# A change to a kernel

A Trainium2 kernel in Tile. Each change is traced through the code before it is run; then its result is given, and at the end why.

## The inputs

From the reference program:

~~~python
D_MODEL = 2048
BATCH = 1
SEQ = 256
DEPTH = 2
GRID_W = 64
HEAD_DIM = 128
N_MIX_HEADS = 12
N_KV_HEADS = 4
N_MEM_HEADS = 4
N_MEM = 256
NA_WIN_H = 8
NA_WIN_W = 16
Q_BLOCK = 128
D_FF = 4 * D_MODEL
ROPE_THETA = 10000.0
EPS = 1e-6
N_MIXERS = 2
N_A_LAYERS = (DEPTH + 1) // N_MIXERS
N_B_LAYERS = DEPTH // N_MIXERS
MIX_WIDTH = N_MIX_HEADS * HEAD_DIM
KV_WIDTH = N_KV_HEADS * HEAD_DIM
MEM_WIDTH = N_MEM_HEADS * HEAD_DIM
A_IN_WIDTH = 3 * MIX_WIDTH + MEM_WIDTH
B_IN_WIDTH = MIX_WIDTH + 2 * KV_WIDTH + MEM_WIDTH
CAT_WIDTH = MIX_WIDTH + MEM_WIDTH
kernel_name = "hybrid_natten_axialgqa_encoder"
_drawn_inputs = setup_inputs
def setup_inputs(seed: int = 0) -> dict:
    key = jax.random.key(seed)
    ks = jax.random.split(key, 16)
    f32 = jnp.float32
    def dense(k, shape, fan_in):
        return jax.random.normal(k, shape, f32) * (fan_in ** -0.5)
    def gain(k, shape):
        return 1.0 + 0.02 * jax.random.normal(k, shape, f32)
    return {
        "x": jax.random.normal(ks[0], (BATCH, SEQ, D_MODEL), f32),
        "mem": jax.random.normal(ks[1], (BATCH, N_MEM, D_MODEL), f32),
        "mem_norm": gain(ks[2], (D_MODEL,)),
        "attn_norm": gain(ks[3], (DEPTH, D_MODEL)),
        "mlp_norm": gain(ks[4], (DEPTH, D_MODEL)),
        "a_w_in": dense(ks[5], (N_A_LAYERS, D_MODEL, A_IN_WIDTH), D_MODEL),
        "a_rpb": 0.1 * jax.random.normal(ks[6], (N_A_LAYERS, N_MIX_HEADS, 2 * NA_WIN_H - 1, 2 * NA_WIN_W - 1), f32),
        "b_w_in": dense(ks[7], (N_B_LAYERS, D_MODEL, B_IN_WIDTH), D_MODEL),
        "b_q_norm": gain(ks[8], (N_B_LAYERS, HEAD_DIM)),
        "b_k_norm": gain(ks[9], (N_B_LAYERS, HEAD_DIM)),
        "w_mem_kv": dense(ks[10], (DEPTH, D_MODEL, 2 * MEM_WIDTH), D_MODEL),
        "w_o": dense(ks[11], (DEPTH, CAT_WIDTH, D_MODEL), CAT_WIDTH),
        "w_up": dense(ks[12], (DEPTH, D_MODEL, D_FF), D_MODEL),
        "w_down": dense(ks[13], (DEPTH, D_FF, D_MODEL), D_FF),
        "final_norm": gain(ks[14], (D_MODEL,)),
    }
def setup_inputs(seed=0):
    import zlib
    import numpy as np
    out = dict(_drawn_inputs(seed))
    spreads = {}
    factors = {'mem_norm': 8.0,
     'attn_norm': 7.34,
     'a_rpb': 3.061,
     'b_q_norm': 8.0,
     'b_k_norm': 8.0,
     'final_norm': 2.789}
    for name, (base, spread) in spreads.items():
        noise = np.random.default_rng([zlib.crc32(name.encode()), seed]).standard_normal(out[name].shape)
        drawn = base * np.exp(spread * noise) if base else spread * noise
        out[name] = __import__('jax').numpy.asarray(drawn.astype(out[name].dtype))
    for name, factor in factors.items():
        out[name] = (out[name] * factor).astype(out[name].dtype)
    return out
~~~

## The kernel

This version passes the check below.

~~~python
import math
from contextlib import ExitStack
import numpy as np
import concourse.bass as bass
import concourse.tile as tile
from concourse import mybir
from concourse._compat import with_exitstack
F32 = mybir.dt.float32
F32R = mybir.dt.float32r
AF = mybir.ActivationFunctionType
ALU = mybir.AluOpType
AX = mybir.AxisListType
P = 128
D = 2048
SEQ = 256
NT = SEQ // P
KT = D // P
DFF = 8192
HD = 128
NH = 12
NKV = 4
NMH = 4
GRID_W = 64
WIN_H, WIN_W = 8, 16
ROWS = SEQ // GRID_W
THETA = 10000.0
EPS = 1e-6
SCALE = HD**-0.5
CH = 2048
HALF = CH // 2
PARTS = 4
MASKED = -1e30
C_COS = 0
C_SIN = C_COS + NT * HD
C_QN = C_SIN + NT * HD
C_KN = C_QN + HD
C_END = C_KN + HD
XW = KT * SEQ
G_MEM, G_A0, G_A1, G_M0, G_M1 = range(5)
BJ = ROWS + 2
class Work:
    def __init__(self, kind, src, acts, first, begins, last, start, done):
        self.kind, self.src, self.acts = kind, src, acts
        self.first, self.begins, self.last, self.start, self.done = first, begins, last, start, done
@with_exitstack
def encoder_kernel(ctx: ExitStack, tc: tile.TileContext, t: dict, out: bass.AP):
    nc = tc.nc
    const = ctx.enter_context(tc.tile_pool(name="const", bufs=1))
    wpool = ctx.enter_context(tc.tile_pool(name="wpool", bufs=1))
    big = ctx.enter_context(tc.tile_pool(name="big", bufs=2))
    keep = ctx.enter_context(tc.tile_pool(name="keep", bufs=1))
    work = ctx.enter_context(tc.tile_pool(name="work", bufs=2))
    small = ctx.enter_context(tc.tile_pool(name="small", bufs=3))
    ps_acc = ctx.enter_context(tc.tile_pool(name="ps_acc", bufs=4, space=bass.MemoryType.PSUM))
    ps_att = ctx.enter_context(tc.tile_pool(name="ps_att", bufs=4, space=bass.MemoryType.PSUM))
    gains = const.tile([P, 5 * KT], F32, name="gains")
    nc.sync.dma_start(gains, t["gains"])
    h = keep.tile([P, NT, D], F32, name="h")
    mem0 = h.rearrange("p a b -> p (a b)")
    raws = [wpool.tile([P, CH], F32, tag="raw", bufs=3, name=f"raw{c}") for c in range(2)]
    for j in range(8):
        s = slice(j * 512, (j + 1) * 512)
        nc.sync.dma_start(mem0[:, s], t["memT"][:, s])
        if j % 2 == 0:
            s = slice(j * 256, (j + 2) * 256)
            for c in range(2):
                nc.sync.dma_start(raws[c][:, s], t["w_km0"][c][:, s])
    ident = const.tile([P, P], F32, name="ident")
    ones = work.tile([P, P], F32, tag="pT", name="ones")
    nc.gpsimd.memset(ones, 1.0)
    mhalf = const.tile([P, 8], F32, name="mhalf")
    nc.gpsimd.memset(mhalf, -0.5)
    warm = const.tile([P, 1], F32, name="warm")
    nc.scalar.activation(warm, mhalf[:, :1], AF.Exp)
    def gain(which, k):
        return gains[:, which * KT + k : which * KT + k + 1]
    box: dict = {}
    plan: list[Work] = []
    halves = []
    state = {"prep": 0, "tick": 0}
    pending: list = []
    LOOK = 3
    def new_half(i):
        hi = wpool.tile([P, HALF], F32R, tag="hi", bufs=4, name=f"hi{i}")
        lo = wpool.tile([P, HALF], F32R, tag="lo", bufs=4, name=f"lo{i}")
        halves.append((hi, lo))
        return hi, lo
    def prep_to(n):
        while state["prep"] < min(n, 2 * len(plan)):
            i = state["prep"]
            c, hf = divmod(i, 2)
            if hf == 0:
                raw = wpool.tile([P, CH], F32, tag="raw", bufs=3, name=f"raw{c}")
                nc.sync.dma_start(raw, plan[c].src)
                state["raw"] = raw
            split(*new_half(i), state["raw"][:, hf * HALF : (hf + 1) * HALF])
            state["prep"] += 1
    pin = tc.keep_in_program_order
    def later(n, fn, *args):
        pending.append((state["tick"] + n, fn, args))
    def tick():
        state["tick"] += 1
        while True:
            due = [x for x in pending if x[0] <= state["tick"]]
            if not due:
                return
            pending.remove(due[0])
            due[0][1](*due[0][2])
    def m_products(w, hf, i, hi, lo, keep_order=False):
        acts = w.acts()
        for j in range(2):
            k = w.first + hf * 2 + j
            s = slice(j * 512, (j + 1) * 512)
            ah = acts[:, k, i * P : (i + 1) * P]
            al = acts[:, k, SEQ + i * P : SEQ + (i + 1) * P]
            st, sp = w.begins and hf == 0 and j == 0, w.last and hf == 1 and j == 1
            first = nc.tensor.matmul(w.ps[i], ah, hi[:, s], start=st, stop=False)
            if keep_order:
                pin(first)
            nc.tensor.matmul(w.ps[i], ah, lo[:, s], start=False, stop=False)
            nc.tensor.matmul(w.ps[i], al, hi[:, s], start=False, stop=sp)
    def s_products(w, k0, nk, hi, lo):
        acts, ps = w.acts(), w.ps
        for j in range(nk):
            k = k0 + j
            s = slice(j * P, (j + 1) * P)
            nc.tensor.matmul(ps, hi[:, s], acts[:, k, :], start=k == 0, stop=False)
            nc.tensor.matmul(ps[:, SEQ:], lo[:, s], acts[:, k, :SEQ], start=False, stop=k == KT - 1)
    def begin():
        box["memT"] = big.tile([P, KT, 512], F32R, tag="big", name="memT0")
        tiles = {}
        for w in plan[:2]:
            w.start(w)
        for q in range(4):
            for k in range(4 * q, 4 * q + 4):
                split_pair(box["memT"], mem0[:, k * SEQ : (k + 1) * SEQ], G_MEM, k)
                if k % 4 == 0:
                    for c, w in enumerate(plan[:2]):
                        if q % 2 == 0:
                            tiles[c] = new_half(2 * c + q // 2)
                        s = slice(q % 2 * 512, q % 2 * 512 + 512)
                        split(*(x[:, s] for x in tiles[c]), raws[c][:, q * 512 : (q + 1) * 512])
            for c, w in enumerate(plan[:2]):
                s = slice(q % 2 * 512, q % 2 * 512 + 512)
                s_products(w, 4 * q, 4, *(x[:, s] for x in tiles[c]))
        halves[:] = [None] * 4
        state["prep"] = 4
        for w in plan[:2]:
            w.done(w)
        for i in range(4):
            tick()
            prep_to(min(5 + i, 4 + LOOK))
    def run_plan():
        begin()
        n = 4
        for w in plan[2:-2]:
            w.start(w)
            for hf in range(2):
                prep_to(n + LOOK)
                hi, lo = halves[n]
                halves[n] = None
                if w.kind == "S":
                    s_products(w, hf * (KT // 2), KT // 2, hi, lo)
                else:
                    for i in range(NT):
                        m_products(w, hf, i, hi, lo)
                n += 1
                if hf == 1 and w.last:
                    w.done(w)
                tick()
        for i in range(NT):
            for c, w in enumerate(plan[-2:]):
                w.start(w)
                for hf in range(2):
                    m = n + 2 * c + hf
                    prep_to(m + LOOK)
                    m_products(w, hf, i, *halves[m], keep_order=True)
            plan[-1].done(plan[-1], i)
            tick()
    def add_s(src, acts, done):
        def start(w):
            w.ps = ps_acc.tile([P, 512], F32, tag="acc", name="ps_s")
        plan.append(Work("S", src, acts, 0, True, True, start, done))
    def add_m(srcs, acts, done):
        add_ms([(srcs, done)], acts, [(0, c) for c in range(len(srcs))])
    def add_ms(blocks, acts, order):
        ps = {}
        for n, (b, c) in enumerate(order):
            begins = all(o[0] != b for o in order[:n])
            def start(w, b=b, begins=begins):
                if begins:
                    ps[b] = [ps_acc.tile([P, 512], F32, tag="acc", name="ps_m") for _ in range(NT)]
                w.ps = ps[b]
            last = all(o[0] != b for o in order[n + 1 :])
            plan.append(Work("M", blocks[b][0][c], acts, c * 4, begins, last, start, blocks[b][1]))
    def split(dst_hi, dst_lo, src):
        nc.scalar.activation(dst_hi, src, AF.Copy)
        nc.vector.tensor_tensor(dst_lo, src, dst_hi.bitcast(F32), op=ALU.subtract)
    def rstd_of(ss, n, name):
        w = ss.shape[-1]
        v = small.tile([P, w], F32, tag="rs_v", name=f"{name}_v")
        nc.vector.tensor_scalar(v, ss, 1.0 / n, EPS, op0=ALU.mult, op1=ALU.add)
        r = small.tile([P, w], F32, tag="rs_r", name=f"{name}_r")
        nc.gpsimd.tensor_tensor(r, v, mhalf[:, :w], op=ALU.pow)
        return r
    def transposed(dst, srcs, ks, which):
        for a in range(0, len(ks), 2):
            pt = ps_att.tile([P, 2, SEQ], F32, tag="att", name="pt_n")
            for b, k in enumerate(ks[a : a + 2]):
                for i in range(NT):
                    nc.tensor.transpose(pt[:, b, i * P : (i + 1) * P], srcs[i][:, k * P : (k + 1) * P], ident)
            for b, k in enumerate(ks[a : a + 2]):
                split_pair(dst, pt[:, b, :], which, k)
    def split_pair(dst, src, which, k):
        g = gain(which, k)
        nc.scalar.activation(dst[:, k, :SEQ], src, AF.Copy, scale=g)
        nc.vector.scalar_tensor_tensor(dst[:, k, SEQ:], src, g, dst[:, k, :SEQ].bitcast(F32),
                                       op0=ALU.mult, op1=ALU.subtract)
    def along_free(r, res):
        dg = work.tile([P, NT, P], F32, tag="sc", bufs=3, name="diag")
        for i in range(NT):
            nc.vector.tensor_scalar(dg[:, i, :], ident, r[:, i : i + 1], None, op0=ALU.mult)
        pt = ps_att.tile([P, 512], F32, tag="att", name="pt_r")
        nc.tensor.matmul(pt[:, :SEQ], ones, dg.rearrange("p a b -> p (a b)"), start=True, stop=True)
        nc.vector.tensor_copy(res, pt[:, :SEQ])
    def summed(ps, name, row=None, factor=1.0):
        a = work.tile([P, SEQ], F32, tag="sum_a", name=f"{name}_a")
        nc.scalar.activation(a, ps[:, SEQ:], AF.Copy)
        s = work.tile([P, SEQ], F32, tag="sum_s", name=f"{name}_s")
        nc.vector.tensor_tensor(s, ps[:, :SEQ], a, op=ALU.add)
        if row is not None:
            nc.vector.scalar_tensor_tensor(s, s, factor, row, op0=ALU.mult, op1=ALU.mult)
        return s
    def attend(qT, kT, bias=None):
        sc_ps = ps_att.tile([P, NT, SEQ], F32, tag="att", name="sc_ps")
        for s in range(NT):
            i = NT - 1 - s
            qh, ql = qT[:, i * P : (i + 1) * P], qT[:, SEQ + i * P : SEQ + (i + 1) * P]
            nc.tensor.matmul(sc_ps[:, s, :], qh, kT[:, :SEQ], start=True, stop=False)
            nc.tensor.matmul(sc_ps[:, s, :], qh, kT[:, SEQ:], start=False, stop=False)
            nc.tensor.matmul(sc_ps[:, s, :], ql, kT[:, :SEQ], start=False, stop=True)
        sc = work.tile([P, NT, SEQ], F32, tag="sc", bufs=3, name="sc")
        nm = small.tile([P, NT], F32, tag="nm", name="nm")
        sm = small.tile([P, NT], F32, tag="sm", name="sm")
        if bias is not None:
            over = bass.AP(tensor=bias.tensor, offset=bias.offset,
                           ap=[bias.ap[0], [2 * GRID_W, NT], [1, SEQ]])
            nc.vector.tensor_tensor(sc, sc_ps, over, op=ALU.add)
        src = sc_ps if bias is None else sc
        nc.vector.tensor_reduce(nm, src, axis=AX.X, op=ALU.max, negate=True)
        for s in range(NT):
            nc.scalar.activation(sc[:, s, :], src[:, s, :], AF.Exp, bias=nm[:, s : s + 1],
                                 accum_out=sm[:, s : s + 1])
        rs = small.tile([P, NT], F32, tag="rs", name="rs")
        nc.vector.reciprocal(rs, sm)
        for s in range(NT):
            nc.vector.tensor_scalar(sc[:, s, :], sc[:, s, :], rs[:, s : s + 1], None, op0=ALU.mult)
        return sc
    def attend2(sc):
        pt = ps_att.tile([P, NT, SEQ], F32, tag="att", name="pt_a")
        for s in range(NT):
            i = NT - 1 - s
            for k in range(NT):
                nc.tensor.transpose(pt[:, k, i * P : (i + 1) * P], sc[:, s, k * P : (k + 1) * P], ident)
        pT = work.tile([P, 2, NT, SEQ], F32R, tag="pT", name="pT")
        split(pT[:, 0], pT[:, 1], pt)
        return pT
    def attend3(pT, v, head, cat):
        av = ps_att.tile([P, 512], F32, tag="att", name="av")
        for k in range(NT):
            nc.tensor.matmul(av[:, :SEQ], v(0, k), pT[:, 0, k, :], start=k == 0, stop=False)
            nc.tensor.matmul(av[:, :SEQ], v(0, k), pT[:, 1, k, :], start=False, stop=False)
            nc.tensor.matmul(av[:, :SEQ], v(1, k), pT[:, 0, k, :], start=False, stop=k == NT - 1)
        split(cat[:, head, :SEQ], cat[:, head, SEQ:], av[:, :SEQ])
    def attention(jobs, at, gap=1, lag=1):
        def step(n, job, prev):
            qT, kT, bias, v, head, cat = job
            if n == 0:
                res = attend(qT, kT, bias)
            elif n == 1:
                res = attend2(prev)
            else:
                return attend3(prev, v, head, cat)
            results[n, head] = res
        results = {}
        for t in range(len(jobs) + 2):
            for n in range(3):
                if 0 <= t - n < len(jobs):
                    j = t - n
                    later(at + gap * j + lag * n,
                          lambda n=n, job=jobs[j]: step(n, job, results.get((n - 1, job[4]))))
    ssq = [keep.tile([P, NT, 4], F32, name=f"ssq{i}") for i in range(4)]
    def get(name):
        return lambda: box[name]
    def keys(name):
        return keep.tile([P, NMH, 512], F32R, tag="keys", name=name)
    def values(pool, tag, name):
        return pool.tile([P, 2, NT, 512], F32R, tag=tag, name=name)
    def head_of(v, hd):
        return lambda part, kt: v[:, part, kt, hd * HD : (hd + 1) * HD]
    def put_values(v, ps, scale):
        for i in range(NT):
            r = scale[:, i : i + 1]
            nc.scalar.activation(v[:, 0, i, :], ps[i], AF.Copy, scale=r)
            nc.vector.scalar_tensor_tensor(v[:, 1, i, :], ps[i], r, v[:, 0, i, :].bitcast(F32),
                                           op0=ALU.mult, op1=ALU.subtract)
    def km_done(layer, hd):
        def f(w):
            if layer == 0:
                later((5, 5, 1, 1)[hd], put, w)
            else:
                put(w)
        def put(w):
            if hd == 0:
                box["km"] = keys("km")
            s = summed(w.ps, "km", box["mem_row"])
            split(box["km"][:, hd, :SEQ], box["km"][:, hd, SEQ:], s)
        return f
    def vm_done(w):
        box["vm"] = values(keep, "values", "vm")
        put_values(box["vm"], w.ps, box["mem_col"])
    def add_mem(layer):
        for hd in range(NMH):
            add_s(t[f"w_km{layer}"][hd], get("memT"), km_done(layer, hd))
        add_m([t[f"w_vm{layer}"][c] for c in range(4)], get("memT"), vm_done)
    mem_sq = work.tile([P, 512], F32, tag="b_o", bufs=3, name="mem_sq")
    def mem_squares(j):
        m = mem0[:, j * 512 : (j + 1) * 512]
        if j == 0:
            pin(nc.scalar.activation(mem_sq, m, AF.Square))
        else:
            y = work.tile([P, 512], F32, tag="b_y", name="mem_y")
            pin(nc.scalar.activation(y, m, AF.Square))
            nc.vector.tensor_tensor(mem_sq, mem_sq, y, op=ALU.add)
    def mem_stats():
        pt = ps_att.tile([P, 512], F32, tag="att", name="pt_m")
        for i in range(NT):
            for b in range(2):
                nc.tensor.matmul(pt[:, i : i + 1], mem_sq[:, b * SEQ + i * P : b * SEQ + (i + 1) * P], ones[:, :1],
                                 start=b == 0, stop=b == 1)
        box["mem_col"] = keep.tile([P, NT], F32, name="mem_col")
        nc.vector.tensor_copy(box["mem_col"], rstd_of(pt[:, :NT], D, "mem"))
        box["mem_row"] = keep.tile([P, SEQ], F32, name="mem_row")
        along_free(box["mem_col"], box["mem_row"])
    def mem_again(j):
        if j == 0:
            box["memT"] = big.tile([P, KT, 512], F32R, tag="big", name="memT1")
        m = work.tile([P, 2, SEQ], F32, tag="sc", bufs=3, name="mem_p")
        nc.sync.dma_start(m, t["memT"][:, j * 512 : (j + 1) * 512].rearrange("p (a b) -> p a b", a=2))
        for b in range(2):
            split_pair(box["memT"], m[:, b, :], G_MEM, 2 * j + b)
    def x_load():
        for i in range(NT):
            pin(nc.sync.dma_start(h[:, i, :], t["x"][i * P : (i + 1) * P, :]))
        box["xT"] = []
        for a in range(2):
            y = work.tile([P, 8, SEQ], F32, tag="l4", name="xT")
            pin(nc.sync.dma_start(y.rearrange("p a b -> p (a b)"), t["xT"][:, a * XW // 2 : (a + 1) * XW // 2]))
            box["xT"].append(y)
    def x_stats():
        ss = small.tile([P, NT], F32, tag="ss0", name="x_ss")
        for i in range(NT):
            for b in range(4):
                sq = work.tile([P, 512], F32, tag="b_y2", name="sq")
                nc.scalar.activation(sq, h[:, i, b * 512 : (b + 1) * 512], AF.Square, accum_out=ssq[0][:, i, b : b + 1])
        nc.vector.tensor_reduce(ss, ssq[0], axis=AX.X, op=ALU.add)
        box["x_col"] = keep.tile([P, NT], F32, name="x_col")
        nc.vector.tensor_copy(box["x_col"], rstd_of(ss, D, "x"))
        box["x_row"] = keep.tile([P, SEQ], F32, name="x_row")
        along_free(box["x_col"], box["x_row"])
    def x_norm(j):
        if j == 0:
            box["nT"] = big.tile([P, KT, 512], F32R, tag="big", name="nT0")
        for k in (2 * j, 2 * j + 1):
            split_pair(box["nT"], box["xT"][k // 8][:, k % 8, :], G_A0, k)
    add_mem(0)
    GH = 4
    def a_v_done(g):
        def f(w):
            box["v", g] = values(work, "l4", "va")
            put_values(box["v", g], w.ps, box["x_col"])
        return f
    def a_q_done(hd):
        def f(w):
            q = work.tile([P, 512], F32R, tag="b_y", name="qT")
            s = summed(w.ps, "q", box["x_row"], SCALE)
            split(q[:, :SEQ], q[:, SEQ:], s)
            box["q", hd] = q
        return f
    def a_k_done(hd):
        def f(w):
            k = work.tile([P, 512], F32R, tag="b_y2", name="kT")
            s = summed(w.ps, "k", box["x_row"])
            split(k[:, :SEQ], k[:, SEQ:], s)
            b = work.tile([P, BJ * GRID_W], F32, tag="b_o", bufs=3, name="bias")
            nc.sync.dma_start(b, t["bias"][hd])
            attention([(box.pop(("q", hd)), k, b, head_of(box["v", hd // GH], hd % GH), hd, box["cat"])], 1)
        return f
    def a_qm_done(hd):
        def f(w):
            if hd == 0:
                box["cat"] = big.tile([P, KT, 512], F32R, tag="big", name="cat0")
            q = work.tile([P, 512], F32R, tag="b_y", name="qmT")
            s = summed(w.ps, "qm", box["x_row"], SCALE)
            split(q[:, :SEQ], q[:, SEQ:], s)
            attention([(q, box["km"][:, hd, :], None, head_of(box["vm"], hd), NH + hd, box["cat"])], 1)
        return f
    for hd in range(NMH):
        add_s(t["w_aqm"][hd], get("nT"), a_qm_done(hd))
    for g in range(NH // GH):
        add_m([t["w_av"][g * 4 + c] for c in range(4)], get("nT"), a_v_done(g))
        for hd in range(g * GH, (g + 1) * GH):
            add_s(t["w_aq"][hd], get("nT"), a_q_done(hd))
            add_s(t["w_ak"][hd], get("nT"), a_k_done(hd))
    def sum_squares(which, i, nb):
        sq = work.tile([P, 512], F32, tag="b_y2", name="sq")
        nc.scalar.activation(sq, h[:, i, nb * 512 : (nb + 1) * 512], AF.Square,
                             accum_out=ssq[which][:, i, nb : nb + 1])
    def total(which):
        s = small.tile([P, NT], F32, tag="ss0", name="ss_t")
        nc.vector.tensor_reduce(s, ssq[which], axis=AX.X, op=ALU.add)
        return s
    def o_done(layer, nb):
        def f(w):
            which = 2 * layer
            for i in range(NT):
                hs = h[:, i, nb * 512 : (nb + 1) * 512]
                nc.vector.tensor_tensor(hs, w.ps[i], hs, op=ALU.add)
                sum_squares(which, i, nb)
            if nb == 0:
                box["hT"] = big.tile([P, KT, 512], F32R, tag="big", name=f"hT{layer}")
            later(1, transposed, box["hT"], [h[:, i, :] for i in range(NT)],
                  list(range(nb * 4, nb * 4 + 4)), (G_M0, G_M1)[layer])
            if nb == 3:
                def inv():
                    v = small.tile([P, NT], F32, tag="rs_v", name="mlp_v")
                    nc.vector.tensor_scalar(v, total(which), 1.0 / D, EPS, op0=ALU.mult, op1=ALU.add)
                    box["inv"] = keep.tile([P, NT], F32, tag="inv", name="inv")
                    nc.vector.reciprocal(box["inv"], v)
                later(2, inv)
        return f
    def up_done(layer, part, m):
        def f(w):
            if m == 0 and part == 0:
                box["h1"] = big.tile([P, KT, 512], F32R, tag="big", name=f"h1_{layer}")
            h1 = box["h1"]
            s = summed(w.ps, "up")
            r = work.tile([P, SEQ], F32, tag="pT", name="relu2")
            nc.vector.scalar_tensor_tensor(r, s, 0.0, s, op0=ALU.max, op1=ALU.mult)
            split(h1[:, m, :SEQ], h1[:, m, SEQ:], r)
            if part == PARTS - 1 and m == KT - 1:
                if layer == 0:
                    for j in range(8):
                        later(2 + 3 * j, mem_again, j)
                else:
                    later(2, load_gf)
        return f
    def load_gf():
        box["gf"] = big.tile([P, D], F32, tag="big", name="gf")
        nc.sync.dma_start(box["gf"], bass.AP(tensor=t["gf"].tensor, offset=t["gf"].offset, ap=[[0, P], [1, D]]))
    def times_gf(nb):
        s = slice(nb * 512, (nb + 1) * 512)
        for i in range(NT):
            nc.vector.tensor_tensor(h[:, i, s], h[:, i, s], box["gf"][:, s], op=ALU.mult)
    def down_done(layer, part, nb):
        def f(w):
            for i in range(NT):
                hs = h[:, i, nb * 512 : (nb + 1) * 512]
                nc.vector.scalar_tensor_tensor(hs, w.ps[i], box["inv"][:, i : i + 1], hs,
                                               op0=ALU.mult, op1=ALU.add)
            if part == PARTS - 1:
                for i in range(NT):
                    sum_squares(2 * layer + 1, i, nb)
                if layer == 1:
                    later(1, times_gf, nb)
                elif nb == 3:
                    def f2():
                        box["nT"] = big.tile([P, KT, 512], F32R, tag="big", name="nT1")
                        box["rstd"] = keep.tile([P, NT], F32, name="rstd1")
                        nc.vector.tensor_copy(box["rstd"], rstd_of(total(1), D, "n1"))
                    later(1, f2)
                    later(3, rope_load)
                    for b in range(4):
                        later(2 + 2 * b, lambda b=b: transposed(box["nT"], [h[:, i, :] for i in range(NT)],
                                                                list(range(b * 4, b * 4 + 4)), G_A1))
        return f
    def finish(w, i):
        last = slice(D - 512, D)
        hs = h[:, i, last]
        nc.vector.scalar_tensor_tensor(hs, w.ps[i], box["inv"][:, i : i + 1], hs, op0=ALU.mult, op1=ALU.add)
        sum_squares(3, i, 3)
        s = small.tile([P, 1], F32, tag="ss0", name="ss_f")
        nc.vector.tensor_reduce(s, ssq[3][:, i, :], axis=AX.X, op=ALU.add)
        r = rstd_of(s, D, "fin")
        nc.vector.scalar_tensor_tensor(hs, hs, r, box["gf"][:, last], op0=ALU.mult, op1=ALU.mult)
        for a in range(3):
            p = h[:, i, a * 512 : (a + 1) * 512]
            if a == 2:
                nc.vector.tensor_scalar(p, p, r, None, op0=ALU.mult)
            else:
                nc.scalar.activation(p, p, AF.Copy, scale=r)
        for a in (0, 3, 2, 1):
            c = slice(a * 512, (a + 1) * 512)
            (nc.sync if a > 1 else nc.scalar).dma_start(out[i * P : (i + 1) * P, c], h[:, i, c])
    def add_tail(layer):
        first, second, third, late = 3, 0, 1, 2
        for n in (0, 2):
            if n:
                order = [(b, c) for b in range(2) for c in range(4)]
            else:
                order = [(b, c) for b in range(2) for c in (first, second)]
                order += [(b, c) for c in (third, late) for b in range(2)]
            add_ms([([t[f"w_o{layer}"][nb * 4 + c] for c in range(4)], o_done(layer, nb)) for nb in (n, n + 1)],
                   get("cat"), order)
        for part in range(PARTS):
            for m in range(KT):
                add_s(t[f"w_up{layer}"][part * KT + m], get("hT"), up_done(layer, part, m))
            for nb in range(4):
                add_m([t[f"w_down{layer}"][(part * 4 + nb) * 4 + c] for c in range(4)], get("h1"),
                      finish if layer == 1 and part == PARTS - 1 and nb == 3 else down_done(layer, part, nb))
    add_tail(0)
    def rope_tables(name, c, factor=1.0):
        cst = box["cst"]
        g = cst[:, c : c + HD]
        cg = keep.tile([P, NT, HD], F32, tag="cos", name=f"cos_{name}")
        sg = keep.tile([P, NT, HD], F32, tag="sin", name=f"sin_{name}")
        gs = g.rearrange("p (a b c) -> p a b c", a=2, b=2)
        for i in range(NT):
            pin(nc.vector.scalar_tensor_tensor(cg[:, i, :], cst[:, C_COS + i * HD : C_COS + (i + 1) * HD], factor, g,
                                               op0=ALU.mult, op1=ALU.mult))
            s = cst[:, C_SIN + i * HD : C_SIN + (i + 1) * HD].rearrange("p (a b c) -> p a b c", a=2, b=2)
            d = sg[:, i, :].rearrange("p (a b c) -> p a b c", a=2, b=2)
            for b in range(2):
                pin(nc.vector.scalar_tensor_tensor(d[:, :, b, :], s[:, :, b, :], factor, gs[:, :, 1 - b, :],
                                                   op0=ALU.mult, op1=ALU.mult))
        box["rope"] = (cg, sg)
    def rope_load():
        box["cst"] = work.tile([P, C_END], F32, tag="l4", name="cst")
        pin(nc.sync.dma_start(box["cst"], t["cst"]))
        later(4, rope_tables, "k", C_KN)
    def heads_T(src, nh, dst):
        for a in range(0, nh, 2):
            pt = ps_att.tile([P, 2, SEQ], F32, tag="att", name="pt_h")
            for b in range(2):
                for i in range(NT):
                    nc.tensor.transpose(pt[:, b, i * P : (i + 1) * P],
                                        src[i][:, (a + b) * HD : (a + b + 1) * HD], ident)
            split(dst[:, a : a + 2, :SEQ], dst[:, a : a + 2, SEQ:], pt)
    def normed_heads(w):
        cg, sg = box["rope"]
        outs = []
        for i in range(NT):
            y2 = work.tile([P, 4, HD], F32, tag="b_y2", name="b_y2")
            ss = small.tile([P, 4], F32, tag="b_ss", name="b_ss")
            for j in range(4):
                nc.scalar.activation(y2[:, j, :], w.ps[i][:, j * HD : (j + 1) * HD], AF.Square,
                                     scale=box["rstd"][:, i : i + 1], accum_out=ss[:, j : j + 1])
            r = rstd_of(ss, HD, "b_r")
            nc.gpsimd.tensor_scalar(r, r, box["rstd"][:, i : i + 1], None, op0=ALU.mult)
            y = work.tile([P, 4, HD], F32, tag="b_y", name="b_y")
            for j in range(4):
                nc.scalar.activation(y[:, j, :], w.ps[i][:, j * HD : (j + 1) * HD], AF.Copy, scale=r[:, j : j + 1])
            o = work.tile([P, 4, HD], F32, tag="b_o", bufs=3, name="b_o")
            nc.vector.tensor_tensor(o, y, cg[:, i, None, :].to_broadcast([P, 4, HD]), op=ALU.mult)
            yv = y.rearrange("p h (a b c) -> p h a b c", a=2, b=2)
            y2v = y2.rearrange("p h (a b c) -> p h a b c", a=2, b=2)
            sv = sg[:, i, :].rearrange("p (a b c) -> p a b c", a=2, b=2)
            for a in range(2):
                for b in range(2):
                    nc.vector.tensor_tensor(y2v[:, :, a, b, :], yv[:, :, a, 1 - b, :],
                                            sv[:, None, a, b, :].to_broadcast([P, 4, 32]), op=ALU.mult)
            nc.vector.tensor_tensor(o, o, y2, op=ALU.add)
            outs.append(o.rearrange("p a b -> p (a b)"))
        return outs
    def b_k_done(w):
        outs = normed_heads(w)
        box["kT"] = keys("kT1")
        later(1, heads_T, outs, NKV, box["kT"])
        later(3, rope_tables, "q", C_QN, SCALE)
    def b_v_done(w):
        box["vb"] = values(keep, "values", "vb")
        put_values(box["vb"], w.ps, box["rstd"])
    def b_q_done(blk):
        def f(w):
            outs = normed_heads(w)
            qT = work.tile([P, 4, 512], F32R, tag="l4", name="qT1")
            later(1, heads_T, outs, 4, qT)
            kvs = [(blk * 4 + j) // (NH // NKV) for j in range(4)]
            attention([(qT[:, j, :], box["kT"][:, kv, :], None, head_of(box["vb"], kv), blk * 4 + j, box["cat"])
                       for j, kv in enumerate(kvs)], 1, 2, 3)
        return f
    def b_qm_done(w):
        outs = []
        rs = small.tile([P, NT], F32, tag="mx", name="qm_s")
        nc.vector.tensor_scalar(rs, box["rstd"], SCALE, None, op0=ALU.mult)
        for i in range(NT):
            y = work.tile([P, 4, HD], F32, tag="b_y", name="b_ym").rearrange("p a b -> p (a b)")
            nc.scalar.activation(y, w.ps[i], AF.Copy, scale=rs[:, i : i + 1])
            outs.append(y)
        qT = work.tile([P, 4, 512], F32R, tag="l4", name="qmT1")
        box["cat"] = big.tile([P, KT, 512], F32R, tag="big", name="cat1")
        later(1, heads_T, outs, NMH, qT)
        attention([(qT[:, j, :], box["km"][:, j, :], None, head_of(box["vm"], j), NH + j, box["cat"])
                   for j in range(NMH)], 1, 0, 0)
    def blocks(nb):
        return [t["w_b"][nb * 4 + c] for c in range(4)]
    add_mem(1)
    add_m(blocks(5), get("nT"), b_qm_done)
    add_m(blocks(3), get("nT"), b_k_done)
    add_m(blocks(4), get("nT"), b_v_done)
    for blk in range(3):
        add_m(blocks(blk), get("nT"), b_q_done(blk))
    add_tail(1)
    for j in range(8):
        later(1 + j // 2, mem_squares, j)
    later(2, lambda: pin(nc.sync.dma_start(ident, t["ident"])))
    later(5, mem_stats)
    later(5, x_load)
    for j in range(8):
        later(8 + j, x_norm, j)
    later(10, x_stats)
    run_plan()
    assert not pending, pending
def s_chunks(w):
    n = w.shape[1] // P
    return np.ascontiguousarray(w.reshape(KT, P, n, P).transpose(2, 1, 0, 3)).reshape(n, P, CH)
def m_chunks(w):
    k, n = w.shape
    x = w.reshape(k // D, 4, 4, P, n // 512, 512).transpose(0, 4, 1, 3, 2, 5)
    return np.ascontiguousarray(x).reshape(-1, P, CH)
def by_feature(x):
    return np.ascontiguousarray(x.T.reshape(KT, P, SEQ).transpose(1, 0, 2)).reshape(P, XW)
def columns(v):
    return np.ascontiguousarray(v.reshape(KT, P).T)
def expanded_bias(rpb):
    nh = rpb.shape[0]
    cols = np.arange(GRID_W)
    c0 = np.clip(cols - WIN_W // 2, 0, GRID_W - WIN_W)
    inside = (cols[None, :] >= c0[:, None]) & (cols[None, :] < c0[:, None] + WIN_W)
    dc = np.clip(cols[None, :] - cols[:, None] + WIN_W - 1, 0, 2 * WIN_W - 2)
    res = np.full((nh, 2, GRID_W, BJ, GRID_W), MASKED, np.float32)
    for r in range(2):
        for j in range(BJ):
            dr = j + ROWS + 1 - r
            res[:, r, :, j, :] = np.where(inside[None], rpb[:, dr][:, dc], np.float32(MASKED))
    return res.reshape(nh, P, BJ * GRID_W)
def rope_angles():
    tok = np.arange(SEQ)
    half = HD // 2
    inv = np.power(np.float32(THETA), -np.arange(0, half, 2, dtype=np.float32) / np.float32(half)).astype(np.float32)
    row = (tok // GRID_W).astype(np.float32)[:, None] * inv
    col = (tok % GRID_W).astype(np.float32)[:, None] * inv
    ang = np.concatenate([row, row, col, col], axis=1)
    sign = np.repeat(np.array([-1, 1, -1, 1], np.float32), half // 2)
    return np.cos(ang).astype(np.float32), (np.sin(ang) * sign).astype(np.float32)
def kernel(**inputs):
    import concourse.bacc as _bacc
    from concourse.bass_utils import run_bass_kernel_spmd as _run
    a = {k: np.asarray(v) for k, v in inputs.items()}
    a_in, b_in = a["a_w_in"][0], a["b_w_in"][0]
    mix, memw = NH * HD, NMH * HD
    cos, sin = rope_angles()
    def by_tile(x):
        return x.reshape(NT, P, HD).transpose(1, 0, 2).reshape(P, NT * HD)
    cst = np.concatenate(
        [by_tile(cos), by_tile(sin)]
        + [np.broadcast_to(a[n][0][None, :], (P, HD)) for n in ("b_q_norm", "b_k_norm")],
        axis=1,
    )
    arrays = {
        "x": np.ascontiguousarray(a["x"][0]),
        "xT": by_feature(a["x"][0]),
        "memT": by_feature(a["mem"][0]),
        "gains": np.concatenate([columns(v) for v in (a["mem_norm"], *a["attn_norm"], *a["mlp_norm"])], axis=1),
        "ident": np.eye(P, dtype=np.float32),
        "cst": np.ascontiguousarray(cst),
        "gf": np.ascontiguousarray(a["final_norm"]),
        "bias": expanded_bias(a["a_rpb"][0]),
        "w_aq": s_chunks(a_in[:, :mix]),
        "w_ak": s_chunks(a_in[:, mix : 2 * mix]),
        "w_av": m_chunks(a_in[:, 2 * mix : 3 * mix]),
        "w_aqm": s_chunks(a_in[:, 3 * mix :]),
        "w_b": m_chunks(b_in),
    }
    for i in range(2):
        arrays[f"w_km{i}"] = s_chunks(a["w_mem_kv"][i][:, :memw])
        arrays[f"w_vm{i}"] = m_chunks(a["w_mem_kv"][i][:, memw:])
        arrays[f"w_o{i}"] = m_chunks(a["w_o"][i])
        arrays[f"w_up{i}"] = s_chunks(a["w_up"][i])
        arrays[f"w_down{i}"] = m_chunks(a["w_down"][i])
    nc = _bacc.Bacc("TRN2", target_bir_lowering=False, num_devices=1)
    t = {
        n: nc.dram_tensor(f"in_{n}", v.shape, mybir.dt.from_np(v.dtype), kind="ExternalInput").ap()
        for n, v in arrays.items()
    }
    out = nc.dram_tensor("out_0", (SEQ, D), F32, kind="ExternalOutput").ap()
    with tile.TileContext(nc, schedule_with_timeline_sim=True) as tc:
        encoder_kernel(tc, t, out)
    r = _run(nc, [{f"in_{n}": v for n, v in arrays.items()}], core_ids=[0])
    return r.results[0]["out_0"].reshape(1, SEQ, D)
~~~

## The check

Each version is built for the chip and then run in the instruction-level simulator with its race detector on. The run must end, and the outputs must be finite and agree with the reference within bounds. A version can fail by a data race, a semaphore race, a deadlock, NaN or inf, wrong values, a read of memory that it has not written, or a refusal by the build. The simulator fills memory that was never written with NaN and refuses most reads of bytes that still belong to an earlier tile. Tile gives a tile its slot at its first write; tiles of one tag take their slots in the order in which the code first writes them, while other ready work may be reordered; a deadlock over slots is found when the kernel is built.

## Change 1, to the kernel above

~~~diff
--- before.py
+++ after.py
@@ -68,6 +68,9 @@
     ident = const.tile([P, P], F32, name="ident")
     ones = work.tile([P, P], F32, tag="pT", name="ones")
     nc.gpsimd.memset(ones, 1.0)
+    idle = ps_att.tile([P, P], F32, tag="att", name="idle")
+    for _ in range(11):
+        nc.tensor.matmul(idle, ones, ones, start=True, stop=True)
     mhalf = const.tile([P, 8], F32, name="mhalf")
     nc.gpsimd.memset(mhalf, -0.5)
     warm = const.tile([P, 1], F32, name="warm")
@@ -106,19 +109,20 @@
                 return
             pending.remove(due[0])
             due[0][1](*due[0][2])
-    def m_products(w, hf, i, hi, lo, keep_order=False):
+    def m_products(w, hf, i, hi, lo, keep_order=False, ps=None, c0=0, n=512):
         acts = w.acts()
+        ps = w.ps[i] if ps is None else ps
         for j in range(2):
             k = w.first + hf * 2 + j
-            s = slice(j * 512, (j + 1) * 512)
+            s = slice(j * 512 + c0, j * 512 + c0 + n)
             ah = acts[:, k, i * P : (i + 1) * P]
             al = acts[:, k, SEQ + i * P : SEQ + (i + 1) * P]
             st, sp = w.begins and hf == 0 and j == 0, w.last and hf == 1 and j == 1
-            first = nc.tensor.matmul(w.ps[i], ah, hi[:, s], start=st, stop=False)
+            first = nc.tensor.matmul(ps, ah, hi[:, s], start=st, stop=False)
             if keep_order:
                 pin(first)
-            nc.tensor.matmul(w.ps[i], ah, lo[:, s], start=False, stop=False)
-            nc.tensor.matmul(w.ps[i], al, hi[:, s], start=False, stop=sp)
+            nc.tensor.matmul(ps, ah, lo[:, s], start=False, stop=False)
+            nc.tensor.matmul(ps, al, hi[:, s], start=False, stop=sp)
     def s_products(w, k0, nk, hi, lo):
         acts, ps = w.acts(), w.ps
         for j in range(nk):
@@ -168,14 +172,18 @@
                 if hf == 1 and w.last:
                     w.done(w)
                 tick()
-        for i in range(NT):
-            for c, w in enumerate(plan[-2:]):
-                w.start(w)
-                for hf in range(2):
-                    m = n + 2 * c + hf
-                    prep_to(m + LOOK)
-                    m_products(w, hf, i, *halves[m], keep_order=True)
-            plan[-1].done(plan[-1], i)
+        for w in plan[-2:]:
+            w.start(w)
+        for i in range(NT):
+            for b in range(i + 1):
+                c0, nc_ = b * 256, 512 // (i + 1)
+                ps = plan[-1].ps[i] if b == 0 else ps_acc.tile([P, 512], F32, tag="acc", name="ps_m")
+                for c, w in enumerate(plan[-2:]):
+                    for hf in range(2):
+                        m = n + 2 * c + hf
+                        prep_to(m + LOOK)
+                        m_products(w, hf, i, *halves[m], keep_order=True, ps=ps[:, :nc_], c0=c0, n=nc_)
+                plan[-1].done(plan[-1], i, ps[:, :nc_], c0, nc_, b == i)
             tick()
     def add_s(src, acts, done):
         def start(w):
@@ -289,7 +297,7 @@
                     j = t - n
                     later(at + gap * j + lag * n,
                           lambda n=n, job=jobs[j]: step(n, job, results.get((n - 1, job[4]))))
-    ssq = [keep.tile([P, NT, 4], F32, name=f"ssq{i}") for i in range(4)]
+    ssq = [keep.tile([P, NT, 4 + i // 3], F32, name=f"ssq{i}") for i in range(4)]
     def get(name):
         return lambda: box[name]
     def keys(name):
@@ -484,15 +492,22 @@
                         later(2 + 2 * b, lambda b=b: transposed(box["nT"], [h[:, i, :] for i in range(NT)],
                                                                 list(range(b * 4, b * 4 + 4)), G_A1))
         return f
-    def finish(w, i):
-        last = slice(D - 512, D)
+    def finish(w, i, ps, c0, n, ends):
+        last = slice(D - 512 + c0, D - 512 + c0 + n)
         hs = h[:, i, last]
-        nc.vector.scalar_tensor_tensor(hs, w.ps[i], box["inv"][:, i : i + 1], hs, op0=ALU.mult, op1=ALU.add)
-        sum_squares(3, i, 3)
+        nc.vector.scalar_tensor_tensor(hs, ps, box["inv"][:, i : i + 1], hs, op0=ALU.mult, op1=ALU.add)
+        sq = work.tile([P, 512], F32, tag="b_y2", name="sq")
+        nc.scalar.activation(sq[:, :n], hs, AF.Square, accum_out=ssq[3][:, i, 3 + c0 // 256 : 4 + c0 // 256])
+        if not ends:
+            nc.vector.tensor_tensor(hs, hs, box["gf"][:, last], op=ALU.mult)
+            return
         s = small.tile([P, 1], F32, tag="ss0", name="ss_f")
-        nc.vector.tensor_reduce(s, ssq[3][:, i, :], axis=AX.X, op=ALU.add)
+        nc.vector.tensor_reduce(s, ssq[3][:, i, : 4 + i], axis=AX.X, op=ALU.add)
         r = rstd_of(s, D, "fin")
         nc.vector.scalar_tensor_tensor(hs, hs, r, box["gf"][:, last], op0=ALU.mult, op1=ALU.mult)
+        if c0:
+            p = h[:, i, D - 512 : D - 512 + c0]
+            nc.vector.tensor_scalar(p, p, r, None, op0=ALU.mult)
         for a in range(3):
             p = h[:, i, a * 512 : (a + 1) * 512]
             if a == 2:
~~~

### Trace

1. The hunks in order.
   - (a) New `idle` tile `[P, P]` F32 in `ps_att`, tag `att`, with 11 matmuls of `ones` by `ones`.
   - (b) `m_products` gains `ps`, `c0`, `n`. It writes a given PSUM view and takes columns `j*512+c0 .. +n` of `hi`/`lo`.
   - (c) The tail of `run_plan`: both `w.start` calls come first. Row tile 1 is cut into two column blocks of 256, the second in a new `acc` tile.
   - (d) `ssq[3]` widens to `[P, 2, 5]`.
   - (e) `finish` takes `ps, c0, n, ends`. It squares with its own `sq`, multiplies early by `gf`, reduces `: 4 + i`, and rescales the earlier half.

2. Hunk (a). Who writes `ones` before the matmuls? `nc.gpsimd.memset(ones, 1.0)` stands directly above them, and Tile tracks that dependency. The output is 128 fp32 columns, 512 bytes in one 2 KiB bank, with `start=True, stop=True` each time. All eleven run on TensorE, and the Trainium skill's PSUM page says matmuls start and complete in program order. The tile is never read, so no value depends on it. Next on tag `att` come `pt_m` and others; the four slots recycle after the last idle matmul. `ones` stays in its `pT` slot until `mem_stats` and `along_free` read it, as before. No fault here.

3. Hunk (b) in ordinary calls. With the defaults, `ps = w.ps[i]` and `s = slice(j*512, j*512+512)`, so the plain path keeps its operands. With `c0=256, n=256`: j=0 gives 256:512 and j=1 gives 768:1024, both inside HALF=1024. The output `ps[:, :256]` matches 256 moving columns. Shapes are legal.

4. Tail bookkeeping. Could `halves[m]` be missing on the second pass? The four halves n..n+3 are never set to None in the tail, and `hi`/`lo` have bufs=4, so all four stay live. `prep_to` is capped at `2 * len(plan)`, so no fifth half is requested after them. For i=0 there is one block: c0=0, nc_=512, `ps = plan[-1].ps[0]`. For i=1, nc_=256: b=0 uses `plan[-1].ps[1]`, and b=1 calls `ps_acc.tile`. Tag `acc` has four slots. The tiles of the last block are two plus this one, so one slot beyond them exists and earlier ones have been read by their `down_done`. No slot cycle appears.

5. Accumulation, question: does each output block receive all 16 k tiles? The last `add_m` has four sources, with order `[(0,0),(0,1),(0,2),(0,3)]`. So plan[-4] has first=0 and begins=True, plan[-3] has first=4, plan[-2] has first=8, and plan[-1] has first=12 and last=True. The loop `for w in plan[2:-2]` runs plan[-4] and plan[-3] into `w.ps[0]` and `w.ps[1]` over all 512 columns, k=0..7. The tail runs k=8..15.
   - i=0: `ps[0]` holds k=0..7 and gets k=8..15. Complete.
   - i=1, b=0: `ps[1][:, :256]` holds k=0..7 of columns 0..255 and gets k=8..15 from c0=0. Complete.
   - i=1, b=1: the new tile receives only k=8..15 of columns 256..511. The k=0..7 part for those columns lies in `ps[1][:, 256:]`, and no line reads or copies it.

6. Flags of that block. `st = w.begins and hf == 0 and j == 0`: begins is False for plan[-2] and plan[-1], so every one of the 2*2*2*3 = 24 matmuls has `start=False`. What does the first one meet? The bank served an earlier `acc` tile, whose matmuls wrote all 512 columns and left their bits set. By the Trainium skill's PSUM page, a matmul without `first_mm` adds where the bit is set and overwrites where it is clear. So k=8..15 is added onto an old block's finished sums. Even with clear bits, k=0..7 would be absent. Whether the simulator counts this accumulation as a read of another tile's bytes is not settled by the printed lines. Following the written bits gives finite sums of stale data.

7. Where the wrong sum goes. `finish` for i=1, c0=256 does `hs = ps * inv + hs` on h columns 1792..2047. It then squares them into `ssq[3][:, 1, 4:5]`, and `r` is formed from that total. Output rows 128..255 are therefore wrong in those 256 columns, and their other columns get a shifted scale. The missing part is half of the last partial contraction and the stale part is a whole other block. Neither is rounding size.

8. Hunk (d). Is column 4 of `ssq[3]` read unwritten? i=0 reduces `: 4`, where columns 0..2 come from `down_done` and column 3 from `finish`. i=1 reduces `: 5`, with column 3 written at c0=0 (`3 + 0`) and column 4 at c0=256 (`3 + 1`). `total` is called with 0, 1 and 2 only. All read bytes are written.

9. Hunk (e), the gain. At i=1, b=0, `ends` is False: h columns 1536..1791 are squared first, then multiplied by `gf`. Tile orders that in-place write after the ScalarE read. At b=1, `if c0` multiplies `D-512 : D-256` by r, which completes that half. At i=0, `ends` is `0 == 0`, c0=0, and the branch is skipped. `sq` `[P, 512]` is used as `[:, :n]`; tag `b_y2` keeps its size. The output DMA follows all four column groups. This part closes.

10. Weighing. The idle matmuls, slot use, shapes, `ssq` indices and gain handling hold. The certain fault, on every schedule, is the second column block of row tile 1: it drops k=0..7 and, with `start=False` throughout, adds to what the bank held. The expected outcome is finite but wrong values. A refusal of the accumulation onto an earlier tile's bytes is the main alternative.

Verdict before the run: it gives wrong values (chance of passing: 2 in 100).

### Result

The version read memory that it had not written, or went out of bounds.

~~~text
RuntimeError: Attempt to read data for psum tensor ps_m_17564 (id: 401) accessed memory that's potentially conflicting with
  - ps_m_17269 (line 200, id: 397)
~~~

## Trying a fix

Steps 5 and 6 found it: `ps_m_17564` (id 401) is the extra `acc` tile of row tile 1. Its first `start=False` matmul reads bytes of `ps_m_17269` (id 397, line 200), likely an earlier down block's tile, four ids back in a four-slot tag.

~~~diff
--- before.py
+++ after.py
@@ -178,5 +178,5 @@
             for b in range(i + 1):
                 c0, nc_ = b * 256, 512 // (i + 1)
-                ps = plan[-1].ps[i] if b == 0 else ps_acc.tile([P, 512], F32, tag="acc", name="ps_m")
+                ps = plan[-1].ps[i][:, c0 : c0 + nc_]
                 for c, w in enumerate(plan[-2:]):
                     for hf in range(2):
~~~

Each block now continues on the columns that already hold k=0..7, so no foreign bytes are read and all 16 k tiles arrive. `ps[:, :nc_]` stays the whole view. The new risk is one bank shared by the first block's `finish` read and the second block's matmuls; Tile orders two engines on one bank. No PSUM is added. The gain and `ssq` steps, never reached before, look complete. Chance of passing: 92 in 100.

The patched version stopped with an error in the simulator.

~~~text
RuntimeError: I-17564: start=False matmul into ps_m_17416 outside an open accumulation group in that PSUM bank (none started, already stopped, or the data belongs to another group): missing start=True?
~~~

### A second try, on top of the first

The first fault is gone: no foreign tile is named. The patch fell short, because it put both blocks in one bank. For row tile 1, plan[-4] opens one group over 512 columns. In the tail the b=0 pass ends with `stop=sp` true at plan[-1], hf=1, j=1, which closes that bank's group. The b=1 pass then starts with `start=False`, since `w.begins` is False; I-17564 is likely its first matmul and `ps_m_17416` likely `ps[1]`. Here each block gets its own bank and one group over k=0..15. A later stop would leave the group open while `finish` reads. So the third tile is appended where plan[-4] begins, the two leading chunks are cut the same way, and the tail picks `ps[i + b]`.

~~~diff
--- before.py
+++ after.py
@@ -168,5 +168,10 @@
                 else:
                     for i in range(NT):
-                        m_products(w, hf, i, hi, lo)
+                        cuts = i + 1 if w in plan[-4:] else 1
+                        for b in range(cuts):
+                            if b and w.begins and hf == 0:
+                                w.ps.append(ps_acc.tile([P, 512], F32, tag="acc", name="ps_m"))
+                            nc_ = 512 // cuts
+                            m_products(w, hf, i, hi, lo, ps=w.ps[i + b][:, :nc_], c0=b * 256, n=nc_)
                 n += 1
                 if hf == 1 and w.last:
@@ -178,5 +183,5 @@
             for b in range(i + 1):
                 c0, nc_ = b * 256, 512 // (i + 1)
-                ps = plan[-1].ps[i][:, c0 : c0 + nc_]
+                ps = plan[-1].ps[i + b]
                 for c, w in enumerate(plan[-2:]):
                     for hf in range(2):
~~~

Each of the three blocks now starts once at plan[-4], adds k=0..15 in its own bank and stops once at plan[-1], before `finish` reads it. The list `w.ps` is shared by the four chunks, so the appended tile reaches the tail. The risk is the fifth `acc` tile over four slots: it waits for the preceding block's first tile, whose `down_done` stands earlier, so no cycle shows. The untested `finish` code remains. Chance of passing: 92 in 100.

The patched version passed the check.

The pass shows that three tiles, each begun at plan[-4] and stopped at plan[-1], satisfy the check; it was not run on a chip. The patch cures the fault and keeps the column split, at the price of a third `acc` tile held from plan[-4] on. Which earlier tile and which matmul the messages' names stand for stays a likely reading. The idle matmuls and the early gain passed only with the rest, unproven alone. The first try's "never reached before" goes too far: the `finish` calls for i=0 and for i=1, b=0, the early gain among them, stand in the code before the matmuls of i=1, b=1.

## Why change 1 failed

The deciding rule is the check's: the simulator refuses most reads of bytes that still belong to an earlier tile, and a `start=False` matmul reads what it adds to. Before the change each `w.ps[i]` was begun over its full 512 columns at plan[-4] and stopped only at plan[-1], so the tail always added into its own group.

The second run adds the simulator's rule that, for matmuls like these that write all 128 partitions, a group is open per bank: the first block's `stop` ended it for the other columns too. By the Trainium skill's PSUM page, `last_mm` acts like 0x0 and the bits stay set, so that version breaks the simulator's rule and not the arithmetic of a chip.

The change itself would do harm on a chip (not run): k=0..7 is missing whatever the bits say.

The trace in hindsight. Steps 5 and 6 found the place. The error is in step 6: after leaving open whether the simulator counts the accumulation as a read of another tile's bytes, it says "Following the written bits gives finite sums of stale data", and step 7 goes on from those sums. Step 10 then ranked wrong values first.

The check says that the simulator "refuses most reads of bytes that still belong to an earlier tile", and step 6 itself had the first matmul adding to data under set bits. An add needs the old value, so the refusal comes at that matmul, before the `finish` call for i=1, b=1 can produce a number.

Step 7 also says the stale part is "a whole other block". Only `ps[:, :256]` is touched, so it is 256 of the 512 columns of one row tile of an earlier block. The patched version gives those columns their own group from k=0 and passes with the `ssq` and gain lines of steps 8 and 9 as they were.

To carry over. When a change moves part of an accumulation group to a new PSUM tile midway, check that the tile's own first matmul has `start=True` and that the partial sums already made reach it. If it starts with `start=False` in a reused slot, expect the simulator to refuse the accumulating read before any wrong value appears. In the simulator the `stop` of a block like these, over all 128 partitions, closes the group for the whole bank, so column blocks whose accumulations overlap in time can be given a bank each if one of them stops earlier. Groups that run one after the other, each from its own `start` to its `stop`, can share a bank, as the two in `sc_ps` do.
